# A change to a kernel

A Trainium2 kernel in Tile. Each change is traced through the code before it is run; then its result is given, and at the end why.

## The inputs

From the reference program:

~~~python
D_MODEL = 1024
BATCH = 1
SEQ = 1024
DEPTH = 1
DEC_BATCH = 8
DEC_SEQ = 1
PAST_LEN = 1024
PAGE_SIZE = 128
N_MEM = 256
NSA_HEADS = 8
NSA_KV_HEADS = 2
NSA_GROUP = NSA_HEADS // NSA_KV_HEADS
HEAD_DIM = 64
CMP_BLOCK = 32
CMP_STRIDE = 16
SEL_BLOCK = 64
SEL_TOP = 16
WINDOW = 512
Q_BLOCK = 128
N_KV_SLOTS = 4
FORCE_BONUS = 1e4
GLA_HEADS = 4
GLA_DK = 64
GLA_DV = 128
GLA_GATE_RANK = 16
GLA_GATE_TAU = 16.0
GLA_CHUNK = 64
X_HEADS = 4
X_HEAD_DIM = 128
N_BUCKETS = 32
MAX_DISTANCE = 128
D_FF = 2816
CONV_W = 3
N_BRANCH = 3
EPS = 1e-6
NEG_INF = -1e30
TINY = 1e-30
NSA_QW = NSA_HEADS * HEAD_DIM
NSA_KVW = 6 * NSA_KV_HEADS * HEAD_DIM
NSA_GW = 3 * NSA_HEADS
GLA_KW = GLA_HEADS * GLA_DK
GLA_VW = GLA_HEADS * GLA_DV
X_W = X_HEADS * X_HEAD_DIM
IN_SIZES = (NSA_QW, NSA_KVW, NSA_GW, GLA_KW, GLA_KW, GLA_VW, GLA_GATE_RANK, GLA_VW, X_W, N_BRANCH * D_MODEL)
D_IN = sum(IN_SIZES)
kernel_name = 'nsa_gla_memory_hybrid_step'
~~~

The reference program's inputs, by name, type and shape:

~~~text
x_prompt: float32 [1, 1024, 1024]
x_sample: float32 [8, 1, 1024]
cache_kv: float32 [80, 128, 4, 2, 64]
cache_win: float32 [8, 512, 2, 2, 64]
state_gla: float32 [8, 4, 64, 128]
state_conv: float32 [8, 2, 2816]
cache_mem: float32 [8, 256, 2, 4, 128]
page_table: int32 [8, 8]
mem_prompt: float32 [1, 256, 1024]
g_mix: float32 [1024]
w_in: float32 [1024, 6440]
g_nsa_q: float32 [64]
g_nsa_k: float32 [3, 64]
cmp_k_pe: float32 [32, 64]
cmp_k_w1: float32 [32, 64, 64]
cmp_k_w2: float32 [64, 64]
cmp_v_pe: float32 [32, 64]
cmp_v_w1: float32 [32, 64, 64]
cmp_v_w2: float32 [64, 64]
rel_bias: float32 [32, 8]
w_gla_gate: float32 [16, 256]
b_gla_gate: float32 [256]
g_gla_o: float32 [128]
g_mem: float32 [1024]
w_mem_kv: float32 [1024, 1024]
g_x_q: float32 [128]
g_x_k: float32 [128]
w_nsa_out: float32 [512, 1024]
w_gla_out: float32 [512, 1024]
w_x_out: float32 [512, 1024]
w_o: float32 [1024, 1024]
g_ffn: float32 [1024]
w_up: float32 [1024, 5632]
conv_w: float32 [3, 2816]
conv_b: float32 [2816]
w_down: float32 [2816, 1024]
~~~

## The kernel

This version passes the check below. Parts that the changes do not touch are left out, as marked.

~~~python
from contextlib import ExitStack
import numpy as np
import concourse.bass as bass
import concourse.tile as tile
from concourse import mybir
FT = mybir.dt.float32
FR = mybir.dt.float32r
I32 = mybir.dt.int32
AF = mybir.ActivationFunctionType
OP = mybir.AluOpType
AX = mybir.AxisListType
PSUM = bass.MemoryType.PSUM
DRAM = bass.MemoryType.DRAM
P = 128
D = 1024
S = 1024
NB = 8
# ... lines 18 to 23 stand in the diff
C_AT = (5, 6, 8, 9)
LAG = 4
T_X = (3, 4, 1)
T_XD = 2
T_GLA = 4
T_NK = 1
T_Q = 20
T_MIX = 1
N_MIX = 5
# ... lines 33 to 35 left out
FF = 2816
FT_N = FF // P
# ... lines 38 to 47 left out
def _onehot(rel, ok):
    rel = np.asarray(rel).reshape(-1)
    ok = np.broadcast_to(np.asarray(ok).reshape(-1), rel.shape)
# ... lines 51 to 53 left out
def _const_tables():
# ... lines 55 to 75 left out
    f["s4"] = (p[:, None] % 32 == np.arange(32)[None, :])
# ... lines 77 to 80 left out
    for k, a in f.items():
        off[k] = (cols, a.shape[1])
        cols += a.shape[1]
# ... lines 84 to 87 left out
    wi = 8 * c8 + j8
# ... lines 89 to 106 left out
def body(ctx, tc, A):
    nc = tc.nc
    V, SC, G, PE, SY = nc.vector, nc.scalar, nc.gpsimd, nc.tensor, nc.sync
# ... lines 110 to 112 left out
    wp = ctx.enter_context(pool("wp"))
    dp = ctx.enter_context(tc.tile_pool(name="dp", bufs=1, space=DRAM))
# ... lines 115 to 120 left out
    def bank_t():
        return pt.tile([P, 512], FT, name="bt")
    def bank_s():
        return ps.tile([P, 512], FT, name="bs")
    turns = [0]
    def bank_f():
        turns[0] ^= 1
        return (bank_d, bank_t)[turns[0]]()
    def bank_o():
        return po.tile([P, 512], FT, name="bo")
    cb = cp.tile([P, _BIG.shape[1]], FT, name="cb")
# ... lines 132 to 135 left out
    def tr(out, in_):
        k, m = in_.shape
        if m > 64:
            PE.transpose(out, in_, ident[:k, :k])
        else:
            PE.matmul(out, in_, ident[:k, :k], start=True, stop=True)
    def skew(n, *stages):
        for i in range(n + max(lag for lag, _ in stages)):
# ... lines 144 to 148 left out
    def copy(out, in_):
        flip[0] ^= 1
        if flip[0]:
            SC.activation(out, in_, AF.Copy)
        else:
            V.tensor_copy(out, in_)
    def pcopy(out, in_):
        G.tensor_scalar(out, in_, 1.0, 0.0, op0=OP.mult, op1=OP.add)
    def rstd_of(pl, ss, n, dim):
        v = pl.tile([P, n], FT, name=f"rv{n}", bufs=3)
        r = pl.tile([P, n], FT, name=f"rr{n}", bufs=3)
        k = ss.shape[0]
        V.tensor_scalar(v[:k], ss, 1.0 / dim, EPS, op0=OP.mult, op1=OP.add)
        G.tensor_tensor(r[:k], v[:k], C("mhalf")[:k, :n], op=OP.pow)
        return r
    def split(hi, lo, src, eng=V):
        SC.activation(hi, src, AF.Copy)
        eng.tensor_tensor(lo, src, hi.bitcast(FT), op=OP.subtract)
    def weights(kt, fill, eng=V):
        raw = wp.tile([P, 1024], FT, name="wraw", bufs=3)
        hi = wp.tile([P, 1024], FR, name="whi", bufs=2)
        lo = wp.tile([P, 1024], FR, name="wlo", bufs=2)
        fill(raw.rearrange("p (k m) -> p k m", m=P)[:, :kt])
        n = kt * P
        split(hi[:, :n], lo[:, :n], raw[:, :n], eng)
        return hi.rearrange("p (k m) -> p k m", m=P), lo.rearrange("p (k m) -> p k m", m=P)
    def mm3(out, w, ah, al, kt):
        n, last = 0, 3 * kt - 1
        for k in range(kt):
# ... lines 178 to 187 stand in the diff
            evac(c, cs, b[:, :c1 - c0])
    def dense_chunk(ws, evacs, c, ah, al):
        c0, c1 = CHS[c]
        for w, evac in zip(ws, evacs):
            b = bank_d()[:, :c1 - c0]
            mm3(b, w, lambda k: ah(k)[:, c0:c1], lambda k: al(k)[:, c0:c1], 8)
            evac(c, slice(c0, c1), b)
    def colfill(wap, c0):
        v = wap.rearrange("(k p) m -> p k m", p=P)
        return lambda raw: SY.dma_start(raw, v[:, :, c0:c0 + P])
    def bcast(pl, name, ap, n):
        t = pl.tile([P, n], FT, name=name)
        SY.dma_start(t, bass.AP(tensor=ap.tensor, offset=ap.offset, ap=[[0, P], [1, n]]))
        return t
    def norm_stat(pl, xt, k):
        xn = pl.tile([P, D], FT, name="nxn", bufs=3)
        ss = pl.tile([P, 1], FT, name="nss", bufs=3)
        SC.activation(xn[:k], xt[:k], AF.Square, accum_out=ss[:k])
        return xn, rstd_of(pl, ss[:k], 1, D)
    def norm_apply(xt, xn, r, k, gb):
        V.scalar_tensor_tensor(xn[:k], xt[:k], r[:k, 0:1], gb[:k], op0=OP.mult, op1=OP.mult)
    def norm_rows(pl, xt, k, gb):
        xn, r = norm_stat(pl, xt, k)
        norm_apply(xt, xn, r, k, gb)
        return xn
    def bank_m():
        segs[0] = (segs[0] + 1) % 2
        return (bank_t, bank_s)[segs[0]]()
    def norm_turn(xn, k, hi, lo, t0, bank=bank_t):
        for h in range(2):
            b = bank()
            bv = b[:, :4 * k].rearrange("p (a t) -> p a t", t=k)
            for a in range(4):
                tr(bv[:, a], xn[:k, (4 * h + a) * P:(4 * h + a + 1) * P])
            split(hi[:, 4 * h:4 * h + 4, t0:t0 + k], lo[:, 4 * h:4 * h + 4, t0:t0 + k], bv)
    def norm_block(pl, xt, k, gb, hi, lo, t0):
        norm_turn(norm_rows(pl, xt, k, gb), k, hi, lo, t0)
    def rstd_heads(pl, tag, src, k, n, d, bufs=2):
        sq = pl.tile([P, n * d], FT, name=f"sq{tag}", bufs=bufs)
        SC.activation(sq[:k], src, AF.Square)
        ss = pl.tile([P, n], FT, name=f"ss{tag}", bufs=2)
        V.tensor_reduce(ss[:k], sq[:k].rearrange("p (a d) -> p a d", d=d), axis=AX.X, op=OP.add)
# ... lines 230 to 240 left out
    d_win = dp.tile([S, 256], FT, name="d_win")
    d_q = dp.tile([S, 512], FT, name="d_q")
    d_dec = dp.tile([NB, 1280], FT, name="d_dec")
    d_lr = dp.tile([16, NT], FT, name="d_lr")
    d_z = dp.tile([16 * P, NT], FT, name="d_z")
    d_g = dp.tile([24 * P, NT], FT, name="d_g")
    d_o = [dp.tile([512, S], FT, name=f"d_o{i}") for i in range(3)]
    d_v = dp.tile([NB, 512], FT, name="d_v")
    d_x1 = dp.tile([NT, D], FT, name="d_x1")
# ... lines 250 to 265 left out
    def fill_steps():
        def raw_copy(scale=1.0):
# ... lines 268 to 272 left out
        row = 0
        for c0, n, fn in ((C_XQ, 4, raw_copy()), (C_GQ, 2, raw_copy(0.125)), (C_GK, 2, raw_copy()),
                          (C_GV, 4, raw_copy()), (C_R, 4, silu2)):
# ... lines 276 to 281 left out
        for n, (c0, dst, row, fn) in enumerate(jobs):
# ... lines 283 to 298 left out
        for _ in range(n):
# ... lines 300 to 305 left out
    with pool("xp") as xp, pool("bt", side="right") as bt_:
        xts = []
        def xload(i):
            xts.append(xp.tile([P, D], FT, name="xt", bufs=3))
# ... lines 310 to 351 left out
        SY.dma_start(gqb, bass.AP(tensor=A["g_nsa_q"].tensor, offset=0, ap=[[0, P], [1, 64]]))
        V.tensor_scalar(gqb, gqb, 0.125, None, op0=OP.mult)
        SY.dma_start(gkb, bass.AP(tensor=A["g_nsa_k"].tensor, offset=0, ap=[[0, P], [64, 3], [1, 64]]))
        SY.dma_start(bfar, bass.AP(tensor=A["rel_bias"].tensor, offset=31 * 8, ap=[[0, P], [1, 8]]))
# ... lines 356 to 358 left out
    def cmp_weights(pl):
        pn = pl.tile([32, P], FT, name="pen")
        for s, nm in enumerate("kv"):
            src = A[f"cmp_{nm}_w1"]
# ... lines 363 to 368 left out
        V.tensor_scalar(w2, w2, 0.5, None, op0=OP.mult)
# ... lines 370 to 385 left out
    def mem_kv():
        with pool("xa") as xa:
# ... lines 388 to 392 left out
            for i in range(2):
                xt = mkv[:, i]
# ... lines 395 to 398 left out
            for half in range(2):
                mb = [bank_s(), bank_s()]
                for kk in range(4):
                    raw = wp.tile([P, 1024], FT, name="wraw", bufs=3)
                    hi = wp.tile([P, 1024], FR, name="whi", bufs=2)
                    lo = wp.tile([P, 1024], FR, name="wlo", bufs=2)
# ... lines 405 to 423 left out
    for i in range(2, 6):
        fill, evac = kvjob(i)
# ... lines 426 to 432 left out
        def qfill(raw, g=g):
# ... lines 434 to 436 left out
        dense(8, qfill, hh, hl, lambda c, cs, b, g=g: SC.activation(qT[g][:, cs], b, AF.Copy))
# ... lines 438 to 447 left out
    def nat_turn(i):
        k = P if i < 8 else NB
        ts = slice(i * P, i * P + k)
        b1, b2, bq = bank_t(), bank_t(), bank_s()
        row = atx.tile([P, 768], FT, name="krow", bufs=4)
# ... lines 453 to 482 left out
    def nat_norm(i):
        k = P if i < 8 else NB
        ts = slice(i * P, i * P + k)
        row, qn, r, vs = nat.pop(i)
# ... lines 487 to 490 left out
        SY.dma_start(d_q[ts] if i < 8 else d_dec[:, 768:], qn[:k])
        if i < 8:
            SY.dma_start(o_rows[ts], row[:, :512])
            SY.dma_start(d_win[ts], row[:, 512:])
            if i >= 4:
                SY.dma_start(o_win[(i - 4) * P:(i - 3) * P], row[:, 512:])
        else:
            SY.dma_start(o_rows_s, row[:k, :512])
            SY.dma_start(o_win_s[:, 511], row[:k, 512:])
            SY.dma_start(d_dec[:, :768], row[:k])
    skew(9, (0, lambda n: nat_turn((n + 8) % 9)), (2, lambda n: nat_norm((n + 8) % 9)))
    actx.close()
    def compress(pl, X, k):
        hb = bank_s()
        hv = hb[:, :4 * k].rearrange("p (a c) -> p a c", c=k)
        xT = {}
        def turn(n):
            s, jh = divmod(n, 2)
            t = xT[n] = pl.tile([P, 4, 2, P], FT, name="xT", bufs=2)
            for kv in range(2):
                Xs = X(s, kv, jh)
                b = bank_t()
                bvw = b[:, :4 * k].rearrange("p (a c) -> p a c", c=k)
                for a in range(4):
                    tr(bvw[:, a], Xs[:k, a * P:(a + 1) * P])
                copy(t[:, :, kv, :k], bvw)
                tick(TK[3])
        def mult(n):
            s, jh = divmod(n, 2)
            for j in range(4):
                PE.matmul(hv[:, 2 * s:2 * s + 2], w1[:, s, 4 * jh + j].rearrange("p r e -> p (r e)"), xT[n][:, j, :, :k],
                          start=jh == 0 and j == 0, stop=jh == 1 and j == 3)
        skew(4, (0, turn), (1, mult))
        up = pl.tile([64, 4, P], FT, name="cup", bufs=1)
        hid = pl.tile([64, 4, P], FT, name="chid", bufs=1)
        SC.activation(up[:, :, :k], hv[64:128], AF.Copy)
        V.memset(hid[:, :, k - 1:k], 0.0)
        V.tensor_tensor(hid[:, :, :k - 1], hv[0:64, :, :k - 1], up[:, :, 1:k], op=OP.add)
        for s in range(2):
            V.tensor_scalar(hid[:, 2 * s:2 * s + 2, :k], hid[:, 2 * s:2 * s + 2, :k], pec[:, s:s + 1], None, op0=OP.add)
        hx, ux = hid[:, :, :k], up[:, :, :k]
        SC.activation(ux, hx, AF.Square)
        V.tensor_scalar(ux, ux, 0.044715, 1.0, op0=OP.mult, op1=OP.add)
        V.tensor_tensor(ux, ux, hx, op=OP.mult)
        SC.activation(ux, ux, AF.Tanh, scale=0.7978845608028654)
        V.scalar_tensor_tensor(hx, ux, 1.0, hx, op0=OP.add, op1=OP.mult)
        tick(TK[4])
        ob = bank_s()
        for s in range(2):
            for kv in range(2):
                o = (2 * s + kv) * 64
                PE.matmul(ob[:k, o:o + 64], hid[:, 2 * s + kv, :k], w2[:, s], start=True, stop=True)
# ... lines 543 to 547 left out
                                   gkb[:k, 0], op0=OP.mult, op1=OP.mult)
        return kc, ob[:k, 128:256]
    def gate_in(m0, br, m):
        tg = m0.tile([P, NT], FT, name="tg", bufs=2)
        SY.dma_start(tg, d_g[(br * 8 + m) * P:(br * 8 + m + 1) * P])
        return tg
    def branch_in(m0, br, ot):
        for h in range(4):
# ... lines 556 to 562 stand in the diff
        vc2 = n0.tile([P, 2, 128], FT, name="vc2")
        kT = n0.tile([P, 2, S], FR, name="kT")
        kW = n0.tile([P, 2, 8, 192], FR, name="kW")
        vS = n0.tile([P, 2, 8, 128], FT, name="vS")
        nb_ = n0.tile([P, 8, 256], FT, name="nb_")
        cbi = n0.tile([P, 8, 120], FT, name="cbi")
        ebi = n0.tile([P, 8, 128], FT, name="ebi")
        with pool("nk", side="right") as nk_:
            for i in range(8):
# ... lines 572 to 574 left out
                ks = nk_.tile([P, 4, 2, 64], FR, name="ks", bufs=2)
                split(ks[:, :, 0], ks[:, :, 1], kn.rearrange("p a (k d) -> p (a k) d", d=64))
                tick(TK[6])
                b = bank_t()
                for a in range(4):
                    tr(b[:, a * P:(a + 1) * P], ks[:, a].rearrange("p x d -> p (x d)").bitcast(FT))
# ... lines 581 to 590 left out
            for h in range(8):
                V.tensor_scalar(ebi[:, h], C("edge"), bfar[:, h:h + 1], None, op0=OP.add)
            def mkX(s, kv, jh):
                X = nk_.tile([64, 512], FT, name="Xp", bufs=4)
                SY.dma_start(X.rearrange("c (j d) -> c j d", d=64), o_rows.rearrange("(c j) f -> c j f", j=16)[
                    :, 8 * jh:8 * jh + 8, s * 128 + kv * 64:s * 128 + kv * 64 + 64])
                return X
            kc, vps = compress(nk_, mkX, 64)
            V.memset(vc2, 0.0)
            SC.activation(vc2[:64, 0], vps, AF.Copy)
            V.tensor_copy(vc2[64:128, 1], vps)
            kcs = nk_.tile([64, 2, 2, 64], FR, name="kcs")
            split(kcs[:, :, 0], kcs[:, :, 1], kc[:64].rearrange("p (a d) -> p a d", d=64))
            tick(TK[7])
            b = bank_t()
            for kv in range(2):
                tr(b[:, kv * 64:kv * 64 + 64], kcs[:, kv].rearrange("p a d -> p (a d)").bitcast(FT))
            for kv in range(2):
                copy(kW[:, kv, :, :64], b[:, None, kv * 64:kv * 64 + 64].to_broadcast([P, 8, 64]))
        groups = [(qb, gp) for qb in QB for gp in range(2)]
        npl = nctx.enter_context(pool("np", side="right"))
        rings = [npl.ring(21 * 1024, name="pring")] * 2
        qt = nsa_q(npl, *groups[0])
        tick(TK[8])
        late = []
        for n, (qb, gp) in enumerate(groups):
# ... lines 617 to 621 left out
                nql = nctx.enter_context(pool("nq", side="right"))
                rings = [nql.ring(35 * 1024, name="qring"), rings[0]]
            env = (npl, rings, kT, kW, vS, vc2, nb_, cbi, ebi)
            st = dict(qb=qb, gp=gp, qt=qt)
            fore = list(nsa_scores(st, *env))
            if n + 1 < len(groups):
                fore.insert(len(fore) // 2, lambda n=n: st.update(nxt=nsa_q(npl, *groups[n + 1])))
            back = late[:-LAG] if LAG and n > 1 else late
# ... lines 630 to 635 stand in the diff
            for j, step in enumerate(fore):
                step()
                if n < N_MIX:
                    tick(TK[9])
                while done < len(back) * (j + 1) // len(fore):
                    back[done]()
                    done += 1
            qt = st.get("nxt")
# ... lines 644 to 647 left out
        return mctx, m0, ot, tgs
    def nsa_q(npl, qb, gp, bufs=2):
# ... lines 650 to 653 left out
        qt = npl.tile([P, 2, 4, P], FR, name="qt", bufs=bufs)
        b = bank_t()
        for i in range(4):
            tr(b[:, i * P:(i + 1) * P], qn[:, i].rearrange("p u d -> p (u d)"))
        split(qt[:, 0], qt[:, 1], b.rearrange("p (i t) -> p i t", t=P))
        return qt
    def nsa_scores(st, npl, rings, kT, kW, vS, vc2, nb_, cbi, ebi):
# ... lines 661 to 666 left out
        st["S"] = [None] * 4
        st["W"] = [None] * 4
# ... lines 669 to 675 left out
        def cols(a, b):
            return lambda bank: bank[:, a:b]
        def pair(bank):
            return bank[:, :384].rearrange("p (x c) -> p x c", c=192)
        def segment(i, kaps, ops, cnt):
            segs[0] = (segs[0] + 1) % 5
            bank = (bank_s, bank_d)[segs[0] % 2]()
            for o, kap in kaps:
                for x in range(2):
                    PE.matmul(o(bank), qt[:, x, i], kap, start=x == 0, stop=x == 1)
            for br, o, dst, bias in ops:
                c = cnt[br]
                V.tensor_tensor_reduce(out=dst, in0=o(bank), in1=bias, scale=-1.0,
                                       scalar=3e38 if c[0] == 0 else pp[:, i, c[2] + c[0] - 1:c[2] + c[0]],
                                       op0=OP.add, op1=OP.min,
# ... lines 691 to 693 left out
        def expo(i, br, t):
            SC.activation(t, t, AF.Exp, bias=nm[:, i, br:br + 1], scale=-1.0, accum_out=sm[:, i, br:br + 1])
        def rescale(i, br, t):
            G.tensor_scalar(t, t, rs[:, i, br:br + 1], gv[:, i // 2, i % 2, br:br + 1], op0=OP.mult, op1=OP.mult)
        T = nk * P
        cut = [0, T] if T <= 512 else [0, min(512, T - 256), T]
        u0 = (7 - qb) * 8
        for i in range(4):
# ... lines 702 to 706 left out
            def sel(c0, c1, i=i, kv=kv, cnt=cnt, far=far, nbh=nbh):
                if c0 == 0:
                    st["S"][i] = rings[0].tile([P, T], FT, name="s_s")
# ... lines 710 to 732 left out
                t = st["W"][i] = rings[1].tile([P, nw * P], FT, name="s_w")
# ... lines 734 to 767 left out
    def nsa_blocks(st, npl, rings, kT, kW, vS, vc2, nb_, cbi, ebi):
# ... lines 769 to 790 left out
        def mult(n):
# ... lines 792 to 806 left out
            ot = npl.tile([P, 256], FT, name="ot", bufs=2)
# ... lines 808 to 816 left out
    def nsa_decode(dn):
# ... lines 818 to 831 left out
        SY.dma_start(bias, bass.AP(tensor=d_dbias.tensor, offset=d_dbias.offset, ap=[[0, 4], [SW, 8], [1, SW]]))
# ... lines 833 to 851 left out
        for t in range(4):
# ... lines 853 to 863 left out
            def mkX(s, kv, jh, Gt=Gt):
                X = dn.tile([P, 512], FT, name="Xd", bufs=2)
# ... lines 866 to 941 left out
            s3 = Sd[:, :1024].rearrange("p (j c) -> p j c", c=64)
# ... lines 943 to 1001 left out
    def xatt():
        with pool("xk", side="right") as xk:
# ... lines 1004 to 1022 left out
            with pool("xb", side="right") as xa:
# ... lines 1024 to 1055 left out
                def score(n):
                    i, hf = divmod(n, 2)
# ... lines 1058 to 1070 left out
                    for x in range(2):
                        h = 2 * hf + x
                        SC.activation(pr[:, x], b[:, x * 256:(x + 1) * 256], AF.Exp, bias=nm[:, x:x + 1],
                                      scale=xr[:, h * 8 + i:h * 8 + i + 1], accum_out=sm[:, x:x + 1])
# ... lines 1075 to 1078 left out
                def turn(n):
                    tb = bank_t()
# ... lines 1081 to 1085 left out
                def mult(n):
                    i, hf = divmod(n, 2)
# ... lines 1088 to 1094 left out
                    if hf:
                        ot = xa.tile([P, 512], FT, name="xot", bufs=2)
# ... lines 1097 to 1100 left out
            with pool("xd", side="right") as xd:
# ... lines 1102 to 1108 left out
                def turn(b):
# ... lines 1110 to 1113 left out
                    for m in range(2):
                        tb = bank_t()
# ... lines 1116 to 1134 left out
                for m in range(2):
                    tb = bank_t()
# ... lines 1137 to 1149 left out
                tb = bank_t()
                tr(tb[:, :P], on)
                V.tensor_copy(odec[:, 2], tb[:, :P].rearrange("p (h c) -> p h c", c=32)[:, :, :NB])
    def gla():
        with pool("gp", side="right") as gpl:
# ... lines 1155 to 1247 left out
            def pair(c):
                ab = bank_s()
                kt_ = gpl.tile([P, 2, P], FT, name="kt_", bufs=2)
                tb = bank_t()
# ... lines 1252 to 1287 left out
            def turn(c):
                on = mid[c]
                tb = bank_t()
                for h in range(4):
                    tr(tb[:, h * P:(h + 1) * P], on[:, h * P:(h + 1) * P])
                of = gpl.tile([P, 4, P], FT, name="gof", bufs=1)
                V.scalar_tensor_tensor(of, tb.rearrange("p (h t) -> p h t", t=P), go, rT[:, :, c * P:(c + 1) * P],
                                       op0=OP.mult, op1=OP.mult)
                SY.dma_start(d_o[1].rearrange("(h p) t -> p h t", p=P)[:, :, c * P:(c + 1) * P], of)
# ... lines 1297 to 1299 left out
        with pool("gdl", side="right") as gdl:
# ... lines 1301 to 1304 left out
            SY.dma_start(rd, d_z[12 * P:16 * P].rearrange("(h p) t -> p h t", p=P)[:, :, S:])
# ... lines 1306 to 1312 left out
            for b in range(NB):
                for a in range(2):
                    for h2 in range(2):
                        hs = slice(h2 * 64, h2 * 64 + 64)
# ... lines 1317 to 1319 left out
            for b in range(NB):
# ... lines 1321 to 1325 left out
                for a in range(2):
                    V.tensor_scalar(sd[:, b, a], sd[:, b, a], ed[:, a, b:b + 1], None, op0=OP.mult)
                    V.scalar_tensor_tensor(sd[:, b, a], vb[:, a], gsm[:, 4 + a, b:b + 1], sd[:, b, a],
                                           op0=OP.mult, op1=OP.add)
# ... lines 1330 to 1332 left out
                    PE.matmul(ob[r0:r0 + 32, :P], qz[:, a, b], sd[:, b, a], start=b < 4 and a == 0,
# ... lines 1334 to 1340 left out
            tb = bank_t()
            tr(tb[:, :P], on)
            for h in range(4):
                src = tb[:, :P].rearrange("p (m x h) -> p x m h", m=4, h=4)[:, 0:2, :, h]
                V.scalar_tensor_tensor(odec[:, 1, h].rearrange("p (x m) -> p x m", x=2), src, go,
# ... lines 1346 to 1350 left out
    m0ctx, m0, ot, tgs = nsa()
    mctx = ExitStack()
    fq = ctx.enter_context(pool("fq", side="right"))
    wk = mctx.enter_context(pool("wk", side="right"))
    w_o = A["w_o"].rearrange("(k p) m -> k p m", p=P)
    owt = []
    def w_out(pl):
        k = len(owt)
        raw = wp.tile([P, 1024], FT, name="wraw", bufs=3)
# ... lines 1360 to 1374 stand in the diff
                if n == 2 and m in (3, 5):
                    w_out(wk)
                tg = tgs.pop(0) if tgs else gate_in(m0, br, m)
                def wfill(raw, m=m, br=br, wname=wname):
                    if br:
                        SY.dma_start(raw, A[wname].rearrange("(k p) m -> p k m", p=P)[:, :, m * P:(m + 1) * P])
                    else:
                        v = A[wname].rearrange("(k g d) m -> k d g m", k=2, d=64)
                        for kv in range(2):
                            SY.dma_start(raw[kv * 64:kv * 64 + 64], v[kv, :, :, m * P:(m + 1) * P])
                def mevac(c, cs, b, m=m, n=n, tg=tg):
                    if n == 0:
                        V.scalar_tensor_tensor(acc[:, m, cs], tg[:, cs], 1.0, b, op0=OP.add, op1=OP.mult)
                        return
                    tmp = mo.tile([P, CW], FT, name="mtmp", bufs=2)[:, :b.shape[-1]]
                    V.scalar_tensor_tensor(tmp, tg[:, cs], 1.0, b, op0=OP.add, op1=OP.mult)
                    if n == 1:
# ... lines 1392 to 1402 stand in the diff
            w_out(wo)
        gffn = bcast(wo, "gffn", A["g_ffn"], D)
        cwt = fq.tile([P, 4, FT_N], FT, name="cwt")
        gl = [fq.tile([P, 10, n], FT, name=f"gl{n}") for n in (12, 10)]
        scT = fq.tile([P, FT_N, 16], FT, name="scT")
        cwn = fs.tile([4 * FT_N, P], FT, name="cwn")
        SY.dma_start(cwn[:3 * FT_N], A["conv_w"].rearrange("w (f p) -> (w f) p", p=P))
        SY.dma_start(cwn[3 * FT_N:], A["conv_b"].rearrange("(f p) -> f p", p=P))
# ... lines 1411 to 1421 stand in the diff
            SY.dma_start(xt[:k], xsrc[i] if i < 8 else xdec)
            for hf in range(2):
                cs = slice(hf * 512, (hf + 1) * 512)
                b = bank_s()
                if i == 8:
                    for j in range(8):
                        for w_ in range(2):
                            PE.matmul(b[:40], mst[:, j], owt[j][w_][:, cs], start=j + w_ == 0, stop=j + w_ == 8)
# ... lines 1430 to 1438 stand in the diff
                    norm_turn(*prev)
            if i == 2:
                b = bank_t()
                tr(b[:, :4 * FT_N], cwn)
                V.tensor_copy(cwt.rearrange("p w f -> p (w f)"), b[:, :4 * FT_N])
                b = bank_t()
                for f in range(FT_N):
# ... lines 1446 to 1452 stand in the diff
    fp = ctx.enter_context(pool("fp"))
# ... lines 1454 to 1561 stand in the diff
        "g_x_k", "w_nsa_out", "w_gla_out", "w_x_out", "w_o", "g_ffn", "w_up", "conv_w", "conv_b", "w_down"]
_OUTS = [("y_p", (1, 1024, 1024)), ("y_s", (8, 1, 1024)), ("rows_p", (1, 1024, 4, 2, 64)),
         ("win_p", (1, 512, 2, 2, 64)), ("gla_p", (1, 4, 64, 128)), ("conv_p", (1, 2, 2816)),
         ("mem_kv_p", (1, 256, 2, 4, 128)), ("rows_s", (8, 1, 4, 2, 64)), ("win_s", (8, 512, 2, 2, 64)),
         ("gla_s", (8, 4, 64, 128)), ("conv_s", (8, 2, 2816))]
def build(inputs):
    import concourse.bacc as bacc
    nc = bacc.Bacc("TRN2", target_bir_lowering=False, num_devices=1)
    arrays = {n: np.ascontiguousarray(inputs[n]) for n in _INS}
    arrays["big"], arrays["oh"] = _BIG, _OH
    A = {}
    for n, a in arrays.items():
        A[n] = nc.dram_tensor(f"in_{n}", a.shape, mybir.dt.from_np(a.dtype), kind="ExternalInput").ap()
    for n, shape in _OUTS:
        A[n] = nc.dram_tensor(f"out_{n}", shape, FT, kind="ExternalOutput").ap()
# ... lines 1577 to 1580 left out
def kernel(**inputs):
# ... lines 1582 to 1584 left out
    return tuple(r.results[0][f"out_{n}"] for n, _ in _OUTS)
~~~

## The check

Each version is built for the chip and then run in the instruction-level simulator with its race detector on. The run must end, and the outputs must be finite and agree with the reference within bounds. A version can fail by a data race, a semaphore race, a deadlock, NaN or inf, wrong values, a read of memory that it has not written, or a refusal by the build. The simulator fills memory that was never written with NaN and refuses most reads of bytes that still belong to an earlier tile. Tile gives a tile its slot at its first write; tiles of one tag take their slots in the order in which the code first writes them, while other ready work may be reordered; a deadlock over slots is found when the kernel is built. The race detector takes semaphore waits and drains, with what follows from them, as order. Queue order serves between TensorE's matmuls and transposes, except in the row-tile case below; on another engine it does not order a compute instruction's write after an earlier compute instruction's read, whatever the distance. It also counts as data races, when nothing orders them, two engines on one PSUM bank and 32-partition quadrant, reads included; two matmuls from different row tiles of one tiling mode into one bank and quadrant; and two Pool instructions in which different Q7 cores both read or both write the same 16 partitions, the cores being counted from each operand's start partition. A wait on an engine's compute instruction covers its earlier compute instructions. Most reads of SBUF or PSUM bytes last written under another tensor's name are refused, padding included.

## Change 1, to the kernel above

~~~diff
--- before.py
+++ after.py
@@ -18,6 +18,8 @@
 NT = S + NB
 CHS = ((0, 384), (384, 768), (768, NT))
 CW = 384
+HW = 520
+QUARTERS = ((0, 256), (256, 512), (512, 772), (772, NT))
 QB = (0, 1, 2, 3, 7, 6, 5, 4)
 BT = (0, 0, 0, 0, 0, 0, 2, 2, 4, 6, 7, 8)
 W_AT = (2, 3)
@@ -178,10 +180,9 @@
             for a, b in ((w[0], ah), (w[0], al), (w[1], ah)):
                 PE.matmul(out, a[:, k], b(k), start=n == 0, stop=n == last)
                 n += 1
-    def dense(kt, fill, ah, al, evac, chunks=(0, 1, 2), bank=None):
+    def dense(kt, fill, ah, al, evac, chs=CHS, bank=None):
         w = weights(kt, fill)
-        for c in chunks:
-            c0, c1 = CHS[c]
+        for c, (c0, c1) in enumerate(chs):
             b = (bank or bank_d)()
             cs = slice(c0, c1)
             mm3(b[:, :c1 - c0], w, lambda k: ah(k)[:, cs], lambda k: al(k)[:, cs], kt)
@@ -556,7 +557,7 @@
             of = m0.tile([P, NT], FT, name="of", bufs=2)
             SY.dma_start(of[:, :S], d_o[br][h * P:(h + 1) * P])
             V.tensor_copy(of[:, S:], odec[:, br, h])
-            split(ot[:, h], ot[:, 4 + h], of)
+            split(ot[0][:, h], ot[1][:, h], of)
     def nsa():
         nctx = ExitStack()
         n0 = nctx.enter_context(pool("n0", side="right"))
@@ -630,6 +631,7 @@
             rest = late[len(back):]
             if n == len(groups) - 2:
                 ot = m0.tile([P, 8, NT], FR, name="oo")
+                ot = ot[:, :4], ot[:, 4:]
                 branch_in(m0, 2, ot)
                 tgs = [gate_in(m0, 2, m) for m in range(2)]
             done = 0
@@ -1360,15 +1362,18 @@
         SY.dma_start(raw, w_o[k])
         owt.append((pl.tile([P, D], FR, name=f"oh{k}"), pl.tile([P, D], FR, name=f"ol{k}")))
         split(*owt[k], raw)
+    def fq_tile(name, dt=FR):
+        return fq.tile([P, 8 * HW], dt, name=name)
     with pool("mo") as mo:
         acc = mo.tile([P, 8, NT], FT, name="acc")
         for n, (br, wname) in enumerate(((2, "w_x_out"), (1, "w_gla_out"), (0, "w_nsa_out"))):
             if n == 1:
-                ot = fq.tile([P, 8, NT], FR, name="m_lo")
+                ot = [fq_tile(f"ml{x}")[:, :4 * NT].rearrange("p (k t) -> p k t", t=NT) for x in range(2)]
             elif n == 2:
                 ot = m0.tile([P, 8, NT], FR, name="oo")
-                m_hi = fq.tile([P, 8, NT], FR, name="m_hi")
-                m_lo = fq.tile([P, 8, NT], FR, name="m_lo")
+                ot = ot[:, :4], ot[:, 4:]
+                mh, ml = [[fq_tile(f"{a}{x}").rearrange("p (k t) -> p k t", t=HW) for x in range(2)]
+                          for a in ("mh", "ml")]
             if n:
                 branch_in(m0, br, ot)
             for m in range(8):
@@ -1392,11 +1397,12 @@
                         G.tensor_tensor(acc[:, m, cs], acc[:, m, cs], tmp, op=OP.add)
                         return
                     V.tensor_tensor(tmp, acc[:, m, cs], tmp, op=OP.add)
-                    SC.activation(m_hi[:, m, cs], tmp, AF.Copy, scale=0.5)
-                    V.scalar_tensor_tensor(m_lo[:, m, cs], tmp, 0.5, m_hi[:, m, cs].bitcast(FT),
+                    x, ls = c // 2, slice(cs.start - c // 2 * 512, cs.stop - c // 2 * 512)
+                    SC.activation(mh[x][:, m, ls], tmp, AF.Copy, scale=0.5)
+                    V.scalar_tensor_tensor(ml[x][:, m, ls], tmp, 0.5, mh[x][:, m, ls].bitcast(FT),
                                            op0=OP.mult, op1=OP.subtract)
-                dense(4, wfill, lambda k: ot[:, k], lambda k: ot[:, 4 + k], mevac, bank=bank_f)
-    f_hi, f_lo = m_hi, m_lo
+                dense(4, wfill, lambda k: ot[0][:, k], lambda k: ot[1][:, k], mevac,
+                      chs=QUARTERS if n == 2 else CHS, bank=bank_f)
     m0ctx.close()
     with pool("fs", side="right") as fs, pool("wo") as wo:
         while len(owt) < 8:
@@ -1411,11 +1417,13 @@
         scn = fs.tile([16, FF], FT, name="scn")
         SY.dma_start(scn, A["state_conv"].rearrange("b t f -> (b t) f"))
         prev = None
+        carry = fq.tile([P, FT_N, 2], FT, name="carry")
+        V.memset(carry, 0.0)
         mst = wo.tile([P, 8, 40], FR, name="mst")
         V.memset(mst.bitcast(FT), 0.0)
-        V.tensor_copy(mst[:, :, 0:8], m_hi[:, :, S:])
-        V.tensor_copy(mst[:, :, 32:40], m_lo[:, :, S:])
-        for i in range(9):
+        V.tensor_copy(mst[:, :, 0:8], mh[1][:, :, 512:])
+        V.tensor_copy(mst[:, :, 32:40], ml[1][:, :, 512:])
+        for i in (0, 1, 2, 3, 8, 4, 5, 6, 7):
             k = P if i < 8 else NB
             ts = slice(i * P, i * P + k)
             xt = wo.tile([P, D], FT, name="x2", bufs=3)
@@ -1430,9 +1438,10 @@
                     V.tensor_tensor(xt[:k, cs], xt[:k, cs], b[32:40], op=OP.add)
                 else:
                     n = 0
+                    x, ls = i // 4, slice(i % 4 * P, i % 4 * P + P)
                     for j in range(8):
-                        for a_, w_ in ((m_hi, 0), (m_lo, 0), (m_hi, 1)):
-                            PE.matmul(b[:k], a_[:, j, ts], owt[j][w_][:, cs], start=n == 0, stop=n == 23)
+                        for a_, w_ in ((mh, 0), (ml, 0), (mh, 1)):
+                            PE.matmul(b[:k], a_[x][:, j, ls], owt[j][w_][:, cs], start=n == 0, stop=n == 23)
                             n += 1
                 V.tensor_tensor(xt[:k, cs], xt[:k, cs], b[:k], op=OP.add)
                 if hf == 0 and prev:
@@ -1446,7 +1455,8 @@
                     tr(b[:, f * 16:(f + 1) * 16], scn[:, f * P:(f + 1) * P])
                 V.tensor_copy(scT.rearrange("p f t -> p (f t)"), b[:, :FT_N * 16])
             SY.dma_start(d_x1[ts], xt[:k])
-            prev = norm_rows(wo, xt, k, gffn), k, f_hi, f_lo, i * P
+            x = min(i // 4, 1)
+            prev = norm_rows(wo, xt, k, gffn), k, mh[x], ml[x], i * P - 512 * x
         norm_turn(*prev)
     mctx.close()
     SY.dma_start(A["conv_s"][:, 0], A["state_conv"][:, 1])
@@ -1454,108 +1464,227 @@
     sizes = (3, 3, 3, 3, 3, 3, 2, 2)
     groups = [list(range(sum(sizes[:g]), sum(sizes[:g + 1]))) for g in range(len(sizes))]
     assert groups[-1][-1] == FT_N - 1
-    yacc = fp.tile([P, 8, NT], FT, name="yacc")
-    GW = 2 + S + 24
-    fh = lambda k: f_hi[:, k]
-    fl = lambda k: f_lo[:, k]
-    ups = {}
-    def devac(gi, m, c, cs, b):
+    QN = HW // 2
+    GW = 2 + HW + 24
+    tops = fp.tile([P, 8, 4 * QN], FR, name="tops")
+    def blocks(ph, q):
+        return [[[t[ph][:, 4 * r:4 * r + 4, c * q:(c + 1) * q] for t in (mh, ml)] for c in range(2)] for r in range(2)]
+    def t_view(i, q):
+        return [tops[:, 2 * i + x].rearrange("p (k t) -> p k t", t=QN)[:, :, :q] for x in range(2)]
+    def form(ph, q, tmp):
+        v = tmp.rearrange("p (a k t) -> p a k t", k=4, t=QN)
+        ta, tb, tc_, td = [v[:, a, :, :q] for a in range(4)]
+        (b11, b12), (b21, b22) = [[[x.bitcast(FT) for x in b] for b in row] for row in blocks(ph, q)]
+        V.tensor_tensor(td, b12[0], b12[1], op=OP.add)
+        G.tensor_tensor(tc_, b22[0], b22[1], op=OP.add)
+        V.tensor_tensor(ta, td, b11[0], op=OP.subtract)
+        V.tensor_tensor(ta, ta, b11[1], op=OP.subtract)
+        V.tensor_tensor(tb, tc_, ta, op=OP.subtract)
+        split(*t_view(1, q), tb)
+        G.tensor_tensor(td, tc_, td, op=OP.subtract)
+        split(*t_view(2, q), td)
+        split(*t_view(0, q), ta)
+        V.tensor_tensor(tc_, b21[0], tb, op=OP.subtract)
+        G.tensor_tensor(tc_, tc_, b21[1], op=OP.add)
+        split(*t_view(3, q), tc_)
+    turn3 = [0]
+    def w_half(src, eng=V):
+        turn3[0] = (turn3[0] + 1) % 3
+        if turn3[0]:
+            t = wp.tile([P, 1024], FR, name=("whi", "wlo")[turn3[0] - 1], bufs=2)
+        else:
+            t = fp.tile([P, 1024], FR, name="whl", bufs=2)
+        hi, lo = t[:, :512], t[:, 512:]
+        split(hi, lo, src, eng)
+        return hi.rearrange("p (k m) -> p k m", m=P), lo.rearrange("p (k m) -> p k m", m=P)
+    def plain(ph, q, raw, gx_, dv, us, n1):
+        for r, g in ((raw[1], 1), (raw[0], 0)):
+            hi = wp.tile([P, 1024], FR, name="whi", bufs=2)
+            lo = wp.tile([P, 1024], FR, name="wlo", bufs=2)
+            split(hi, lo, r)
+            w = [x.rearrange("p (k m) -> p k m", m=P) for x in (hi, lo)]
+            for c in range(2):
+                b = bank_f()[:, :q]
+                cs = slice(c * q, (c + 1) * q)
+                mm3(b, w, lambda k: mh[ph][:, k, cs], lambda k: ml[ph][:, k, cs], 8)
+                if not g:
+                    SC.activation(us[:, c], b, AF.Copy)
+                elif c == 0:
+                    SC.activation(gx_[:, 2:2 + q], b, AF.Copy)
+                else:
+                    SC.activation(gx_[:, 2 + q:2 + q + n1], b[:, :n1], AF.Copy)
+                    if ph:
+                        V.tensor_copy(dv[:, :, 2], b[:, n1:])
+    def strassen(ph, q, raw, gx_, dv, us, n1):
+        (b11, b12), (b21, b22) = blocks(ph, q)
+        t1, t2, t3, t4 = [t_view(i, q) for i in range(4)]
+        p1, u2, u4 = [fp.tile([P, QN], FT, name=n)[:, :q] for n in ("p1", "u2", "u4")]
+        X, W, Z = [bank_f() for _ in range(3)]
+        (a11, a12), (a21, a22) = [(r[:, :512], r[:, 512:]) for r in raw]
+        s1, s2, s3, s4 = [fp.tile([P, 512], FT, name="sw", bufs=4) for _ in range(4)]
+        G.tensor_tensor(s1, a21, a22, op=OP.add)
+        G.tensor_tensor(s2, s1, a11, op=OP.subtract)
+        G.tensor_tensor(s3, a11, a21, op=OP.subtract)
+        G.tensor_tensor(s4, a12, s2, op=OP.subtract)
+        def product(bank, src, b, start, stop, eng=V):
+            w = w_half(src, eng)
+            n = 0
+            for k in range(4):
+                for wi, x in ((0, 0), (0, 1), (1, 0)):
+                    PE.matmul(bank[:, :q], w[wi][:, k], b[x][:, k], start=start and n == 0, stop=stop and n == 11,
+                              skip_group_check=not start)
+                    n += 1
+        product(X, a11, b11, True, True)
+        SC.activation(p1, X[:, :q], AF.Copy)
+        product(W, s2, t2, True, True)
+        V.tensor_tensor(u2, W[:, :q], p1, op=OP.add)
+        product(Z, s3, t3, True, True)
+        product(W, s1, t1, False, True)
+        V.tensor_tensor(u4, W[:, :q], p1, op=OP.add)
+        V.tensor_tensor(gx_[:, 2 + q:2 + q + n1], Z[:, :n1], u4[:, :n1], op=OP.add)
+        if ph:
+            V.tensor_tensor(dv[:, :, 2], Z[:, n1:q], u4[:, n1:], op=OP.add)
+        product(X, a12, b21, False, True)
+        SC.activation(us[:, 0], X[:, :q], AF.Copy)
+        product(Z, a22, t4, False, True)
+        V.tensor_tensor(gx_[:, 2:2 + q], Z[:, :q], u2, op=OP.add)
+        product(W, s4, b22, False, True)
+        V.tensor_tensor(us[:, 1], W[:, :q], p1, op=OP.add)
+    def up(ph, f):
+        q = QH[ph]
+        raw = []
+        for c0 in (f * P, FF + f * P):
+            raw.append(wp.tile([P, 1024], FT, name="wraw", bufs=3))
+            colfill(A["w_up"], c0)(raw[-1].rearrange("p (k m) -> p k m", m=P))
+        gx_ = fp.tile([P, GW], FT, name="gx_", bufs=1)
+        us_ = fp.tile([P, HW], FT, name="us", bufs=1)[:, :2 * q]
+        us = us_.rearrange("p (c t) -> p c t", t=q)
+        ng = 2 * q - (NB if ph else 0)
+        dv = gx_[:, 2 + ng:2 + ng + 24].rearrange("p (b x) -> p b x", x=3)
+        V.tensor_copy(gx_[:, 0:2], carry[:, f])
+        if ph:
+            V.tensor_copy(dv[:, :, 0:2], scT[:, f].rearrange("p (b t) -> p b t", t=2))
+        n1 = ng - q
+        if f == 0:
+            plain(ph, q, raw, gx_, dv, us, n1)
+        else:
+            strassen(ph, q, raw, gx_, dv, us, n1)
+        n = ng + (24 if ph else 0)
+        if ph:
+            V.tensor_copy(gl[f // 12][:, 0:2, f % 12], gx_[:, ng:ng + 2])
+            V.tensor_copy(gl[f // 12][:, 2:10, f % 12], dv[:, :, 2])
+        else:
+            V.tensor_copy(carry[:, f], gx_[:, ng:ng + 2])
+        cv = fp.tile([P, GW], FT, name="cv", bufs=1)
+        G.tensor_scalar(cv[:, :n], gx_[:, :n], cwt[:, 0, f:f + 1], cwt[:, 3, f:f + 1], op0=OP.mult, op1=OP.add)
+        V.scalar_tensor_tensor(cv[:, :n], gx_[:, 1:n + 1], cwt[:, 1, f:f + 1], cv[:, :n], op0=OP.mult, op1=OP.add)
+        V.scalar_tensor_tensor(cv[:, :n], gx_[:, 2:n + 2], cwt[:, 2, f:f + 1], cv[:, :n], op0=OP.mult, op1=OP.add)
+        SC.activation(cv[:, :n], cv[:, :n], AF.Gelu_apprx_tanh)
+        a_hi = fp.tile([P, 2 * QN], FR, name="a_hi", bufs=5)[:, :2 * q]
+        a_lo = fp.tile([P, 2 * QN], FR, name="a_lo", bufs=5)[:, :2 * q]
+        G.tensor_tensor(us_[:, :ng], cv[:, :ng], us_[:, :ng], op=OP.mult)
+        if ph:
+            cvd = cv[:, 2 + ng:2 + ng + 24].rearrange("p (b x) -> p b x", x=3)[:, :, 0]
+            G.tensor_tensor(us_[:, ng:], cvd, us_[:, ng:], op=OP.mult)
+        split(a_hi, a_lo, us_)
+        return a_hi, a_lo
+    def w_dn(gi):
+        return A["w_down"].rearrange("(f p) m -> p f m", p=P)[:, groups[gi][0]:groups[gi][-1] + 1]
+    def down(gi, ats, yacc, q):
+        n = len(ats) * P
+        for m in range(8):
+            raw = fp.tile([P, 384], FT, name="draw", bufs=2)
+            hi = fp.tile([P, 384], FR, name="dhi", bufs=2)
+            lo = fp.tile([P, 384], FR, name="dlo", bufs=2)
+            SY.dma_start(raw[:, :n].rearrange("p (k m) -> p k m", m=P), w_dn(gi)[:, :, m * P:(m + 1) * P])
+            split(hi[:, :n], lo[:, :n], raw[:, :n])
+            w = [x.rearrange("p (k m) -> p k m", m=P) for x in (hi, lo)]
+            for c in range(2):
+                cs = slice(c * q, (c + 1) * q)
+                b = bank_s()[:, :q]
+                mm3(b, w, lambda k: ats[k][0][:, cs], lambda k: ats[k][1][:, cs], len(ats))
+                devac(gi, yacc, m, cs, b)
+    def devac(gi, yacc, m, cs, b):
         if gi == 0:
             SC.activation(yacc[:, m, cs], b, AF.Copy)
         else:
             V.tensor_tensor(yacc[:, m, cs], yacc[:, m, cs], b, op=OP.add)
-    def w_dn(gi):
-        return A["w_down"].rearrange("(f p) m -> p f m", p=P)[:, groups[gi][0]:groups[gi][-1] + 1]
-    def down(gi):
-        ats = ups.pop(gi)
-        for m in range(8):
-            dense(len(ats), lambda raw: SY.dma_start(raw, w_dn(gi)[:, :, m * P:(m + 1) * P]),
-                  lambda k: ats[k][0], lambda k: ats[k][1],
-                  lambda c, cs, b: devac(gi, m, c, cs, b), bank=bank_s)
-    for gi, grp in enumerate(groups):
-        ats = ups[gi] = []
-        for f in grp:
-            gx_ = fp.tile([P, GW], FT, name="gx_", bufs=2)
-            V.memset(gx_[:, 0:2], 0.0)
-            dv = gx_[:, 2 + S:].rearrange("p (b x) -> p b x", x=3)
-            V.tensor_copy(dv[:, :, 0:2], scT[:, f].rearrange("p (b t) -> p b t", t=2))
-            def gevac(c, cs, b, gx_=gx_, dv=dv):
-                n = b.shape[-1] - (NB if c == 2 else 0)
-                SC.activation(gx_[:, 2 + cs.start:2 + cs.start + n], b[:, :n], AF.Copy)
-                if c == 2:
-                    V.tensor_copy(dv[:, :, 2], b[:, n:])
-            dense(8, colfill(A["w_up"], FF + f * P), fh, fl, gevac, bank=bank_f)
-            V.tensor_copy(gl[f // 12][:, 0:2, f % 12], gx_[:, S:S + 2])
-            V.tensor_copy(gl[f // 12][:, 2:10, f % 12], dv[:, :, 2])
-            cv = fp.tile([P, GW], FT, name="cv", bufs=2)
-            n = GW - 2
-            G.tensor_scalar(cv[:, :n], gx_[:, :n], cwt[:, 0, f:f + 1], cwt[:, 3, f:f + 1], op0=OP.mult, op1=OP.add)
-            V.scalar_tensor_tensor(cv[:, :n], gx_[:, 1:n + 1], cwt[:, 1, f:f + 1], cv[:, :n], op0=OP.mult, op1=OP.add)
-            V.scalar_tensor_tensor(cv[:, :n], gx_[:, 2:n + 2], cwt[:, 2, f:f + 1], cv[:, :n], op0=OP.mult, op1=OP.add)
-            SC.activation(cv[:, :n], cv[:, :n], AF.Gelu_apprx_tanh)
-            a_hi = fp.tile([P, NT], FR, name="a_hi", bufs=5)
-            a_lo = fp.tile([P, NT], FR, name="a_lo", bufs=5)
-            cvd = cv[:, 2 + S:2 + S + 24].rearrange("p (b x) -> p b x", x=3)[:, :, 0]
-            def uevac(c, cs, b, cv=cv, cvd=cvd, a_hi=a_hi, a_lo=a_lo):
-                w = b.shape[-1]
-                n = w - (NB if c == 2 else 0)
-                t = fp.tile([P, CW], FT, name="au", bufs=2)
-                V.tensor_tensor(t[:, :n], cv[:, cs.start:cs.start + n], b[:, :n], op=OP.mult)
-                if c == 2:
-                    V.tensor_tensor(t[:, n:w], cvd, b[:, n:], op=OP.mult)
-                split(a_hi[:, cs], a_lo[:, cs], t[:, :w])
-            dense(8, colfill(A["w_up"], f * P), fh, fl, uevac, bank=bank_f)
-            ats.append((a_hi, a_lo))
-            if gi and f == grp[0]:
-                down(gi - 1)
+    def y_load(i, hf):
+        k = P if i < 8 else NB
+        xt = spare[:, 512 * (2 * (i % 4) + hf):][:, :512]
+        SY.dma_start(xt[:k], d_x1[i * P:i * P + k, hf * 512:(hf + 1) * 512])
+        return xt
+    def y_half(yacc, t0, i, hf, xt):
+        k = P if i < 8 else NB
+        cs = slice(hf * 512, (hf + 1) * 512)
+        b = bank_t()
+        for a in range(4):
+            tr(b[:k, a * P:(a + 1) * P], yacc[:, 4 * hf + a, i * P - t0:i * P - t0 + k])
+        V.tensor_tensor(xt[:k], xt[:k], b[:k], op=OP.add)
+        dst = A["y_p"].rearrange("b (i p) d -> (b i) p d", p=P)[i] if i < 8 else A["y_s"].rearrange("b t d -> (b t) d")
+        SY.dma_start(dst[:, cs], xt[:k])
+    QH = (256, QN)
+    yflat = fp.tile([P, 8 * HW], FT, name="y0")
+    last = len(groups) - 1
+    form(0, QH[0], yflat)
+    ats = {}
+    for ph in range(2):
+        q = QH[ph]
+        if ph:
+            yflat = fq_tile("ml0", FT)
+        yacc = yflat.rearrange("p (m t) -> p m t", t=HW)
+        for gi, grp in enumerate(groups):
+            ats[gi] = []
+            for f in grp:
+                ats[gi].append(up(ph, f))
+                if gi and f == grp[0]:
+                    down(gi - 1, ats.pop(gi - 1), yacc, q)
+        if ph == 0:
+            spare = fq_tile("mh0", FT)
+            form(1, QN, spare)
+            down(last, ats.pop(last), yacc, q)
+            for i in range(4):
+                for hf in range(2):
+                    y_half(yacc, 0, i, hf, y_load(i, hf))
+            y0 = yflat
     wl = []
     for k in range(2):
         raw = wp.tile([P, 1024], FT, name="wraw", bufs=3)
         hi = wp.tile([P, 1024], FR, name="whi", bufs=2)
         lo = wp.tile([P, 1024], FR, name="wlo", bufs=2)
-        SY.dma_start(raw, w_dn(gi)[:, k])
+        SY.dma_start(raw, w_dn(last)[:, k])
         split(hi, lo, raw)
         wl.append((hi, lo))
-    x_3 = fp.tile([P, 3, D], FT, name="x_3")
-    for i in range(3):
-        SY.dma_start(x_3[:, i], d_x1[i * P:(i + 1) * P])
-    xl = fq.tile([P, 8, NT], FR, name="m_hi").bitcast(FT)
-    for i in range(3, 8):
-        SY.dma_start(xl[:, i, :D], d_x1[i * P:(i + 1) * P])
-    SY.dma_start(xl[:NB, 0, :D], d_x1[S:])
+    xl = y0[:, :4096].rearrange("p (i d) -> p i d", d=D)
+    for i in range(4):
+        SY.dma_start(xl[:, i], d_x1[(4 + i) * P:(5 + i) * P])
+    x8 = [y_load(8, hf) for hf in range(2)]
     for x in range(2):
         f0, n = (0, 12) if x == 0 else (12, 10)
         b = bank_t()
         tr(b[:10 * n, :P], gl[x].rearrange("p t f -> p (t f)"))
-        go_ = fp.tile([P, P], FT, name="go_", bufs=2)
+        go_ = fp.tile([P, P], FT, name="go_", bufs=1)
         V.tensor_copy(go_[:10 * n], b[:10 * n, :P])
         for dst, r0, t in ((A["conv_p"].rearrange("b t (f p) -> (b t) f p", p=P), 0, 2),
                            (A["conv_s"][:, 1].rearrange("b (f p) -> b f p", p=P), 2 * n, 8)):
             SY.dma_start(dst[:, f0:f0 + n], go_[r0:r0 + t * n])
-    def y_half(i, hf):
-        k = P if i < 8 else NB
-        cs = slice(hf * 512, (hf + 1) * 512)
-        xt = x_3[:, i, cs] if i < 3 else xl[:, i % 8, cs]
-        b = bank_t()
-        for a in range(4):
-            tr(b[:k, a * P:(a + 1) * P], yacc[:, 4 * hf + a, i * P:i * P + k])
-        V.tensor_tensor(xt[:k], xt[:k], b[:k], op=OP.add)
-        dst = A["y_p"].rearrange("b (i p) d -> (b i) p d", p=P)[i] if i < 8 else A["y_s"].rearrange("b t d -> (b t) d")
-        SY.dma_start(dst[:, cs], xt[:k])
-    for c, (c0, c1) in enumerate(CHS):
-        cs = slice(c0, c1)
+    at = ats.pop(last)
+    for c in range(2):
+        cs = slice(c * q, (c + 1) * q)
         for m in range(8):
             ms = slice(m * P, (m + 1) * P)
-            b = bank_s()[:, :c1 - c0]
+            b = bank_s()[:, :q]
             n = 0
             for k in range(2):
                 for w_, a_ in ((0, 0), (0, 1), (1, 0)):
-                    PE.matmul(b, wl[k][w_][:, ms], ats[k][a_][:, cs], start=n == 0, stop=n == 5)
+                    PE.matmul(b, wl[k][w_][:, ms], at[k][a_][:, cs], start=n == 0, stop=n == 5)
                     n += 1
-            devac(gi, m, c, cs, b)
+            devac(last, yacc, m, cs, b)
             if m % 4 == 3:
-                for i in ((0, 1, 2), (3, 4, 5), (6, 7, 8))[c]:
-                    y_half(i, m // 4)
+                hf = m // 4
+                for i in ((4, 5), (6, 7, 8))[c]:
+                    y_half(yacc, 512, i, hf, x8[hf] if i == 8 else
+                           xl[:, i - 4, hf * 512:(hf + 1) * 512])
 _INS = ["x_prompt", "x_sample", "cache_kv", "cache_win", "state_gla", "state_conv", "cache_mem", "page_table",
         "mem_prompt", "g_mix", "w_in", "g_nsa_q", "g_nsa_k", "cmp_k_pe", "cmp_k_w1", "cmp_k_w2", "cmp_v_pe",
         "cmp_v_w1", "cmp_v_w2", "rel_bias", "w_gla_gate", "b_gla_gate", "g_gla_o", "g_mem", "w_mem_kv", "g_x_q",
~~~

### Trace

1. Hunks in order.
 - Constants: `HW = 520`, `QUARTERS`.
 - `dense`: `chunks` becomes `chs`, a list of column pairs.
 - `branch_in`, `nsa`: `ot` becomes a pair of views.
 - Mix stage: `m_hi`/`m_lo` become `mh0, mh1, ml0, ml1`, each [P, 8*520]; the last branch runs in four chunks.
 - Output projection: order 0-3, 8, 4-7; new `carry`; `mst` reads `mh[1]`, `ml[1]`.
 - Norm target: halves of 512 and 520 columns.
 - FFN: two token phases, a seven-product block multiply on three `bank_f` banks, new `fp` tags, and reuse of `mh0`, `ml0` and `y0`.

2. Mix-stage coverage. `x = c // 2`, and `ls` subtracts 512x. Chunks 0 and 1 give `mh[0]` columns 0-256 and 256-512. Chunk 2 (512-772) gives `mh[1]` 0-260, and chunk 3 gives 260-520. The last 8 columns of `mh[0]` stay unwritten. Does anything read them? Phase 0 uses q=256 and stops at 512, and the projection reads `i % 4 * P` up to 512. `plain` also stops at 2*256, so no read reaches them.

3. Tag `ml0` carries `ot` for n=1 (4*1032 = 4128 of 4160 elements), then `ml[0]`, then the phase-1 `yflat`. `ml[0]` is first written by `mevac` at n=2, after n=1's matmuls; that n=2 code reads `ot` from `oo`, not from `ml0`. No cycle arises. Tile `oo` is split into `ot[:, :4], ot[:, 4:]`; `branch_in` writes `ot[0][:, h]` and `ot[1][:, h]`, and the matmul lambdas read the same two views.

4. Does the reordered projection destroy input? `norm_turn(*prev)` overwrites `mh[x]`, `ml[x]` columns of the previous row block. For i=3 the target is half 0 at 384. For i=8, `x = min(2, 1)` = 1 and t0 = 1024-512 = 512. For i=4 it is half 1 at 0. Each block's own matmuls precede the overwrite in the code, and block 8's values were copied to `mst` beforehand from `mh[1][:, :, 512:]`, 8 columns. Tile tracks these write-after-read pairs.

5. `form`. `tmp` views 4*4*260 = 4160 = 8*520 elements, which fits. ta = B12-B11, tb = B22-ta, td = B22-B12, and tc_ = B21-tb after both halves of B21 enter. In order: `td` is overwritten only after `ta` has used B12, and `tc_` only after `tb` and `td` have used B22. The views land as 1:tb, 2:td, 0:ta, 3:tc_. So t1..t4 = T1, T2, T3, B21-T2. Operands of `G` are all SBUF, starting at partition 0.

6. `strassen` algebra. `raw[0]` is the up column block and `raw[1]` the gate; `[:512]` is k=0..3.
 - s1=A21+A22, s2=s1-A11, s3=A11-A21, s4=A12-s2.
 - X=P1, copied to `p1`; W=S2T2; u2=P1+P6.
 - Z=S3T3; W gains S1T1, u4=P1+P6+P5.
 - Gate column half 1 = Z+u4 = P1+P6+P5+P7, which is C22.
 - X gains A12B21: C11, the up half 0.
 - Z gains A22(B21-T2); plus u2 gives P1+P6+P7-A22(T2-B21), which is C21.
 - W gains S4B22; plus p1 gives C12.
 All four match the Winograd form, with the fourth sign folded into T4.

7. PSUM accumulation across evacuations. The first product on each bank passes `start=True`; the later ones pass `start=False` throughout. The Trainium skill's PSUM page says a matmul without first_mm adds where the bit is set, that last_mm changes nothing, and that a synchronised mid-group read is allowed. X, W and Z are whole tiles in separate banks, so no other `start` clears their bits. The intermediate reads `W[:, :q]` and `Z[:, :n1]` are ordered by Tile against the next product. Each Vector instruction has one PSUM input.

8. Can three held banks deadlock? `bank_f` alternates, so one call takes d,t,d or t,d,t. X and Z then share one pool, and X is written again after Z starts in the code; with a single buffer Z would have to wait for X's last read. `nat_turn` holds `b1, b2 = bank_t(), bank_t()`, which suggests at least two for t; the count for `bank_d` stands in left-out lines. No printed line shows it to be one. First writes run X, W, Z, the same order as the calls.

9. Convolution indices. Phase 0: q=256, ng=512, n1=256; `gx_` columns 0-2 come from `carry`, then 2-258 and 258-514. Reads reach `2:514`. `carry` takes 512:514, tokens 510 and 511. It was zeroed before the first read. Phase 1: q=260, ng=512, n1=252; gx 2-262, 262-514, decode area 514-538, with slot 2 of each triple from 8 columns 252-260. n=536 and the reads reach 538, all written. `cvd` reads 514+3b, at most 535, inside the written 536. `us_` [512:520] is the decode part, read after its write.

10. Slots. `a_hi` has five: three for a group, a fourth for the next group's first f, then `down` frees three. Phase 0's last group is consumed by `down(last, ...)` before phase 1. `sw` has four, and s1..s4 are first written in that order. `wraw` has three, with two per `up`; the next f's second load only waits. `gx_`, `us`, `cv` with one buffer serialise f against f+1. `us_` is released by `split`, which needs an `a_hi` slot already available. No cycle.

11. Reuse. `spare` takes the slot of `mh0` after phase 0's last reader; phase 1 uses only `mh[1]`, `ml[1]`. `form(1, QN, spare)` rewrites `tops` after phase 0's products. `y_load` uses 8*512 = 4096 elements of `spare`. `xl` overwrites `y0` after phase 0's `y_half` reads. `x8` reuses spare slots 0 and 1, and only 8 rows are written and read. The final loop: c=0 covers blocks 4 and 5 (columns 0-256 of 260), c=1 covers 6, 7 and 8 up to 520. `devac` adds group 7 before each transpose.

12. Space. Old `fp`, padded: 33024+8448+8448+41280+3072+12288+1024 = 107584. New: 33280+16640+2208+2080+2208+20800+8192+3168+8192+9216+512 = 106496. `fq` grows by 66560-66048 = 512 plus `carry` 192. Final stage: net -384 bytes. The mix and projection stages grow by up to 704 bytes; in the projection stage, printed tiles in wp, fq, wk, wo and fs come to about 205.6 KB (thousands of bytes) against about 208 KiB, and the constant tables' width is left out. Their former slack cannot be formed, so this stays a small risk.

13. Hidden callers. A left-out `dense(..., chunks=...)` would fail; the printed callers use positional or default arguments.

14. Precision: T and S operands are split into hi and lo and each product has three terms as before; the extra additions are fp32. Operand column counts of 256 and 260 fit one bank.

15. Weighing: no printed line yields a fault. The riskiest new access is the reopened accumulation on X, W and Z, closed by `start=start and n == 0` on private banks together with `skip_group_check=not start`. Residual risks are the `bank_d` count and SBUF space during the projection. A pass is forecast.

Verdict before the run: it passes the check (chance of passing: 77 in 100).

### Result

The version passed the check. It also gave the right result on a Trainium2 chip.

## Why change 1 passed

A near version read memory that it had not written, or went out of bounds:

~~~text
RuntimeError: Attempt to read data for sbuf tensor cv_19841 (id: 2368) accessed memory that's potentially conflicting with
  - x2_14516 (line 1429, 
~~~

From that version to this one:

~~~diff
--- before.py
+++ after.py
@@ -1574,5 +1574,4 @@
             V.tensor_copy(gl[f // 12][:, 0:2, f % 12], gx_[:, ng:ng + 2])
             V.tensor_copy(gl[f // 12][:, 2:10, f % 12], dv[:, :, 2])
-            n -= 2
         else:
             V.tensor_copy(carry[:, f], gx_[:, ng:ng + 2])
~~~

The tightest place is the decode tail of `cv` in phase 1. There `ng` = 2\*260 - 8 = 512, so `n = ng + (24 if ph else 0)` gives 536. The three convolution steps and the Gelu then write `cv` elements 0 to 535. The reader is `cvd`, which views elements 514 to 537 as eight triples and takes `[:, :, 0]`: 514, 517, up to 514+21 = 535. The last element read is exactly the last one written.

The near version also had `n -= 2`, so `n` was 534 and elements 534 and 535 were left out. Element 535 belongs to the eighth decode row. In that version its bytes had last been written under `x2`, the projection tile, and the message names `cv` and `x2`. The deciding rule comes from the check: most reads of bytes last written under another tensor's name are refused, this one among them. Removing the one line closes the gap.

The source side also holds: the widest read, `gx_[:, 2:n + 2]`, ends at 538, where the last decode triple ends. The kernel before the change had the same exact margin: `n = GW - 2` was 1048, and its last decode read was 1026+21 = 1047.

The trace in hindsight. Step 9 decided it: "at most 535, inside the written 536", the bound that the near version broke. Step 15 named a different place as riskiest, the accumulation on X, W and Z.

Step 13 is false in "the printed callers use positional or default arguments". The mix-stage call passes `chs=QUARTERS if n == 2 else CHS, bank=bank_f` by keyword. The space sums of step 12 recount to 107584, 106496 and a net of -384.

Step 8 rested on the left-out `bank_d` buffer count, step 12 on the constant tables' unseen width, and step 13 on unseen callers. The pass settles all three: the kernel built and ran, in the simulator and on the chip.

To carry over. When a convolution is run over a packed tail and read back with a stride, compare the last element of the strided read with the last element written in that pass; here 535 against `n` = 536 left no spare element.
